# A change to a kernel

A Trainium2 kernel in raw Bass. Each change is traced through the code before it is run; then its result is given, and at the end why.

## The inputs

From the reference program:

~~~python
D_MODEL = 1024
BATCH = 1
SEQ = 512
DEPTH = 2
DEC_BATCH = 8
DEC_SEQ = 1
PAST_LEN = 512
PAGE_SIZE = 128
D_MIX = D_MODEL
ATTN_WIDTH = D_MIX // 2
CONV_CH = D_MIX - ATTN_WIDTH
HEAD_DIM = 64
N_HEADS = ATTN_WIDTH // (2 * HEAD_DIM)
N_SUB = 2 * N_HEADS
V_DIM = 2 * HEAD_DIM
ROT_DIM = HEAD_DIM // 4
ROPE_THETA = 500000.0
CONV_W = 31
CONV_BUF = CONV_W - 1
N_GROUPS = 4
EXP_PER_GROUP = 4
N_EXPERTS = N_GROUPS * EXP_PER_GROUP
TOP_K = 2
D_EXPERT = D_MODEL // 2
Q_BLOCK = 128
EPS = 1e-6
D_IN = 3 * ATTN_WIDTH + 2 * CONV_CH
kernel_name = 'hymba_diffattn_conformer_hiermoe_step'
_drawn_inputs = setup_inputs
def setup_inputs(seed: int = 0) -> dict:
    key = jax.random.key(seed)
    ks = jax.random.split(key, 32)
    f = jnp.float32
    n_pages = PAST_LEN // PAGE_SIZE
    n_phys = (DEC_BATCH * n_pages * 5) // 4
    nrm = lambda k, shape, s: jax.random.normal(k, shape, f) * s
    perm = jax.random.permutation(ks[5], n_phys)[:DEC_BATCH * n_pages]
    return {
        'x_prompt': nrm(ks[0], (BATCH, SEQ, D_MODEL), 1.0),
        'x_sample': nrm(ks[1], (DEC_BATCH, DEC_SEQ, D_MODEL), 1.0),
        'cache_k': nrm(ks[2], (DEPTH, n_phys, PAGE_SIZE, N_SUB, HEAD_DIM), 1.0),
        'cache_v': nrm(ks[3], (DEPTH, n_phys, PAGE_SIZE, N_HEADS, V_DIM), 1.0),
        'state_conv': nrm(ks[4], (DEPTH, DEC_BATCH, CONV_BUF, CONV_CH), 0.5),
        'page_table': perm.reshape(DEC_BATCH, n_pages).astype(jnp.int32),
        'norm1_g': 1.0 + nrm(ks[6], (DEPTH, D_MODEL), 0.02),
        'w_in': nrm(ks[7], (DEPTH, D_MODEL, D_IN), D_MODEL ** -0.5),
        'q_norm_g': 1.0 + nrm(ks[8], (DEPTH, HEAD_DIM), 0.02),
        'k_norm_g': 1.0 + nrm(ks[9], (DEPTH, HEAD_DIM), 0.02),
        'lam_q1': nrm(ks[10], (DEPTH, HEAD_DIM), 0.1),
        'lam_k1': nrm(ks[11], (DEPTH, HEAD_DIM), 0.1),
        'lam_q2': nrm(ks[12], (DEPTH, HEAD_DIM), 0.1),
        'lam_k2': nrm(ks[13], (DEPTH, HEAD_DIM), 0.1),
        'subln_g': 1.0 + nrm(ks[14], (DEPTH, V_DIM), 0.02),
        'conv_w': nrm(ks[15], (DEPTH, CONV_W, CONV_CH), CONV_W ** -0.5),
        'conv_b': nrm(ks[16], (DEPTH, CONV_CH), 0.02),
        'conv_ln_g': 1.0 + nrm(ks[17], (DEPTH, CONV_CH), 0.02),
        'conv_ln_b': nrm(ks[18], (DEPTH, CONV_CH), 0.02),
        'w_out': nrm(ks[19], (DEPTH, D_MIX, D_MODEL), D_MIX ** -0.5),
        'norm2_g': 1.0 + nrm(ks[20], (DEPTH, D_MODEL), 0.02),
        'w_router_group': nrm(ks[21], (DEPTH, D_MODEL, N_GROUPS), D_MODEL ** -0.5),
        'w_router_expert': nrm(ks[22], (DEPTH, D_MODEL, N_EXPERTS), D_MODEL ** -0.5),
        'w_gate': nrm(ks[23], (DEPTH, N_EXPERTS, D_MODEL, D_EXPERT), D_MODEL ** -0.5),
        'w_up': nrm(ks[24], (DEPTH, N_EXPERTS, D_MODEL, D_EXPERT), D_MODEL ** -0.5),
        'w_down': nrm(ks[25], (DEPTH, N_EXPERTS, D_EXPERT, D_MODEL), D_EXPERT ** -0.5),
    }
def setup_inputs(seed=0):
    import zlib
    import numpy as np
    out = dict(_drawn_inputs(seed))
    spreads = {}
    factors = {'subln_g': 15.433,
     'conv_ln_g': 7.567,
     'conv_ln_b': 16.23,
     'q_norm_g': 4.775,
     'lam_q1': 2.728,
     'lam_k1': 3.981,
     'norm2_g': 7.205}
    for name, (base, spread) in spreads.items():
        noise = np.random.default_rng([zlib.crc32(name.encode()), seed]).standard_normal(out[name].shape)
        drawn = base * np.exp(spread * noise) if base else spread * noise
        out[name] = __import__('jax').numpy.asarray(drawn.astype(out[name].dtype))
    for name, factor in factors.items():
        out[name] = (out[name] * factor).astype(out[name].dtype)
    return out
~~~

## The kernel

This version passes the check below. Parts that the changes do not touch are left out, as marked.

~~~python
import math
from contextlib import ExitStack
import numpy as np
import concourse.bass as bass
from concourse import mybir
ALU = mybir.AluOpType
ACT = mybir.ActivationFunctionType
AX = mybir.AxisListType.X
F32 = mybir.dt.float32
BF16 = mybir.dt.bfloat16
I32 = mybir.dt.int32
U32 = mybir.dt.uint32
P = 128
D = 1024
KC = D // P
SEQ, DEC = 512, 8
# ... lines 17 to 20 left out
HEADS, SUBS, HD, VD = 4, 8, 64, 128
AW = 512
PAGES = 4
N_PHYS = 40
PAST = PAGES * P
# ... lines 26 to 34 left out
SCALE = HD ** -0.5
# ... lines 36 to 73 left out
def const_layout():
    at, out = 0, {}
    for name, width in (("ident", P), ("before", P), ("ones", P), ("causal", P), ("iota", P),
                        ("cos", TILES * ROT), ("sin", TILES * ROT), ("own_seq", DEC * SUBS),
# ... lines 78 to 85 left out
def const_table():
# ... lines 87 to 106 left out
    b, h = np.arange(DEC), np.arange(SUBS)
    own = np.zeros((DEC, DEC, SUBS))
    own[b, b, :] = 1
    put("own_seq", own)
    put("row_seq", own.transpose(1, 2, 0).reshape(DEC * SUBS, DEC))
    pair = np.zeros((DEC, SUBS, DEC, HEADS))
# ... lines 113 to 115 left out
    put("pair", pair.reshape(DEC * SUBS, DEC * HEADS))
# ... lines 117 to 148 left out
def hybrid_step(nc, a, o, x_rows, xn_rows):
# ... lines 150 to 162 left out
    with ExitStack() as ctx:
# ... lines 164 to 169 left out
        ring = sb("ring", [P, SLOTS, KC * AW])
        w_last = sb("w_last", [P, KC * AW])
        v_rows = sb("v_rows", [P, TILES, AW])
        qk_t = sb("qk_t", [P, 2, HEADS, AW])
        u_t = sb("u_t", [P, CH, BUF + SEQ])
        conv = sb("conv", [P, CH, TOK])
        probs = sb("probs", [P, 4, AW])
# ... lines 177 to 182 left out
        pages = x[:, 0:4, :].rearrange("p t n -> p (t n)").rearrange("p (s n) -> p s n", n=AW)
        half4 = x[:, 4, :].rearrange("p (s n) -> p s n", n=AW)
        sig_rows = half4
        q_rep = half4
        att_t = half4
        qk_prod = w_last[:, :].rearrange("p (s g n) -> p s g n", s=2, g=PAGES)
# ... lines 189 to 199 left out
        s_dec = u_t[0:DEC * SUBS, 3, 0:PAST + 1]
# ... lines 201 to 212 left out
        lam_vec = qk_flat[:, 3072:3072 + 4 * HD].rearrange("p (s n) -> p s n", n=HD)
# ... lines 214 to 216 left out
        head_rows = sb("head_rows", [P, 2, HD])
# ... lines 218 to 223 left out
        sc_dec = sb("sc_dec", [P, PAGES, DEC * SUBS])
# ... lines 225 to 233 left out
        sn = sb("sn", [DEC, SUBS])
        sn_x = sb("sn_x", [DEC, DEC * SUBS])
        c_dec = u_t[0:DEC * SUBS, 2, BUF:BUF + 40]
        wide_flat = feat[:, 4:6, :].rearrange("p s n -> p (s n)")[:, 0:DEC * PAGES * DEC * HEADS]
        a_wide = wide_flat.rearrange("p (b g n) -> p b g n", b=DEC, g=PAGES)
# ... lines 239 to 261 left out
        pt = sb("pt", [1, DEC * PAGES], I32)
# ... lines 263 to 272 left out
        slots.append(feat[:, :, :].rearrange("p k n -> p (k n)")[:, 0:KC * AW])
# ... lines 274 to 276 left out
        page_in = [sem(f"page_in{s}") for s in range(8)]
        k_used = sem("k_used")
# ... lines 279 to 310 left out
        rep_ok = sem("rep_ok")
        prod_read = sem("prod_read")
# ... lines 313 to 404 left out
        def _(sp):
# ... lines 406 to 423 left out
            with sp.Fori(0, DEPTH) as l:
# ... lines 425 to 429 left out
                for s, u in enumerate((3, 4, 0, 1, 2)):
                    unit(w_in[bass.ds(l, 1), :, :, u * AW:(u + 1) * AW], s, 0, l)
                unit(w_out[bass.ds(l, 1), :, 0:4, :], 5, 0, l)
                def page(cache, s, i):
                    n = sp.value_load(pt[0:1, bass.ds(i, 1)], min_val=0, max_val=N_PHYS - 1)
                    sp.dma_start(pages[:, s, :], cache[bass.ds(l * N_PHYS + n, 1)].rearrange("a p n -> p (a n)"))\
                        .then_inc(page_in[s], 16)
# ... lines 437 to 440 left out
                with sp.Fori(1, 4) as g:
                    for half in range(2):
                        sp.wait_ge(k_used, l * 8 + g * 2 + (half - 1))
                        sp.sem_inc(tick, 1)
                        for j in range(4):
                            page(cache_k, half * 4 + j, g * 8 + (half * 4 + j))
                for half in range(2):
                    sp.wait_ge(k_used, l * 8 + 7 + half)
                    sp.sem_inc(tick, 1)
                    for j in range(4):
                        page(cache_v, half * 4 + j, half * 4 + j)
                sp.wait_ge(prod_read, l * 8 + 10)
# ... lines 453 to 455 left out
                with sp.Fori(1, 4) as g:
                    for half in range(2):
                        sp.wait_ge(v_used, l * 8 + g * 2 + (half - 1))
                        sp.sem_inc(tick, 1)
                        for j in range(4):
                            page(cache_v, half * 4 + j, g * 8 + (half * 4 + j))
# ... lines 462 to 491 left out
                with sp.If(n_spill > 0):
                    sp.wait_ge(dn_ps, l * UNITS + UNITS)
                    sp.sem_inc(tick, 1)
                    with sp.Fori(0, n_spill) as i:
# ... lines 496 to 510 left out
        def _(pe):
# ... lines 512 to 517 left out
            with pe.Fori(0, DEPTH) as l:
# ... lines 519 to 538 left out
                for c in range(CH):
                    if c >= 2:
                        pe.wait_ge(u_ok, l * CH + c - 1)
                    for half in range(2):
                        if c == 0:
                            pe.wait_ge(slot_in[half], l * 16 * loads_of(half) + 16)
                        main, smp = bank[2 * (c % 2) + half], bank[4 + c % 2][:, half * DEC:(half + 1) * DEC]
                        for k in range(KC):
                            w = ring[:, half, k * AW + c * P:k * AW + (c + 1) * P]
                            pe.matmul(main[:, :], w, feat[:, k, 0:SEQ], start=(k == 0), stop=(k == KC - 1))
                            mm = pe.matmul(smp, w, feat[:, k, SEQ:TOK], start=(k == 0), stop=(k == KC - 1))
                        if c == CH - 1:
                            mm.then_inc(slot_used[half], 1)
# ... lines 552 to 562 left out
                def qkv(i):
# ... lines 564 to 571 left out
                    for k in range(KC):
                        for j in range(3):
                            if i == 0 and k == 0:
                                pe.wait_ge(slot_in[2 + j], l * 16 * loads_of(2 + j) + 16)
                            mm = pe.matmul(dst[j][rows_at(t, j), :], feat[:, k, cols(t)],
                                           ring[:, 2 + j, k * AW:(k + 1) * AW], start=(k == 0), stop=(k == KC - 1))
                            if i == TILES - 1 and k == KC - 1:
                                mm.then_inc(slot_used[2 + j], 1)
                    if i == TILES - 1:
                        pe.wait_ge(rep_ok, l * DEC + 6)
# ... lines 582 to 591 left out
                def spread(b):
# ... lines 593 to 595 left out
                    else:
                        pe.wait_ge(rep_ok, l * DEC + b)
# ... lines 598 to 663 left out
                def sampled_scores():
                    pe.wait_ge(dec_in, l + 1)
                    pe.sem_inc(pe_tick, 1)
                    for g in range(PAGES):
                        turn(bank[5][0:DEC * SUBS, g * P:(g + 1) * P], sc_dec[:, g, :], P)
                    pe.matmul(bank[7][0:DEC * SUBS, 0:1], sn_x[:, :], ones[0:DEC, 0:1], start=True, stop=True)\
                        .then_inc(dec_s, 1)
                def sampled_weights():
                    pe.wait_ge(dec_c, l + 1)
                    for g in range(PAGES):
# ... lines 674 to 681 left out
                def sampled_values(b):
                    for j in range(PAGES):
                        slot = (b % 2) * PAGES + j
                        pe.wait_ge(page_in[slot], l * 128 + (b // 2) * 16 + 80)
                        mm = pe.matmul(bank[5][32 * j:32 * j + DEC * HEADS, :], a_wide[:, b, j, :], pages[:, slot, :],
                                       start=(b == 0 and j > 0), stop=(b == DEC - 1))
                    mm.then_inc(v_used, 1)
                pe.wait_ge(rep_ok, l * DEC + DEC)
# ... lines 690 to 740 left out
                def project(t, ks):
# ... lines 742 to 755 left out
                    for k in ks:
                        w = ring[:, 5, :] if k < 4 else w_last
                        for j in range(2):
                            mm = pe.matmul(bank[2 * (t % 2) + j][rows_at(t, j), :], feat[:, k, cols(t)],
                                           w[:, (k % 4) * D + j * AW:(k % 4) * D + (j + 1) * AW],
# ... lines 761 to 879 left out
                with pe.If(n_spill > 0):
                    pe.wait_ge(y_ok, l * 2 * UNITS + 2 * UNITS + 1)
                    pe.sem_inc(pe_tick, 1)
                    with pe.Fori(0, n_spill) as i:
# ... lines 884 to 914 left out
        def _(act):
# ... lines 916 to 918 left out
            with act.Fori(0, DEPTH) as l:
# ... lines 920 to 924 left out
                act.dma_start(head_rows[:, :, :].rearrange("p s n -> p (s n)"),
                              a["heads"][at_l, 0:2 * HD].to_broadcast([P, 2 * HD])).then_inc(params_in, 16)
                act.dma_start(lam_vec.rearrange("p s n -> p (s n)"),
                              a["heads"][at_l, 2 * HD:].to_broadcast([P, 4 * HD])).then_inc(params_in, 16)
# ... lines 929 to 942 left out
                for t in (0, 1, SAMPLE):
                    n = rows_of[t]
                    junk = feat[0:n, 2 * (t % 2):2 * (t % 2) + 2, 0:AW]
                    last = act.activation(junk, x[0:n, t, :].rearrange("p (s n) -> p s n", s=2), ACT.Square,
# ... lines 947 to 962 left out
                    act.activation(u_new, bank[6][0:DEC, :], ACT.Copy).then_inc(ut_ok, 1)
                    act.wait_ge(ut_ok, l + 1)
                    act.dma_start(o["conv_prompt"][at_l].rearrange("a b w c -> (a b w) c"), u_last).then_inc(u_out, 16)
                    act.dma_start(o["conv_sample"][at_l].rearrange("a b w c -> (a b) w c")[:, BUF - 1, :], u_new)\
                        .then_inc(u_out, 16)
                    act.dma_start(o["conv_sample"][at_l].rearrange("a b w c -> (a b) w c")[:, 0:BUF - 1, :],
                                  a["state_conv"][at_l].rearrange("a b w c -> (a b) w c")[:, 1:BUF, :])\
                        .then_inc(u_out, 16)
                def squares(i):
                    t = order[i]
                    n = rows_of[t]
                    act.wait_ge(qkv_ps, l * TILES + i + 1)
                    if i >= 1:
                        act.wait_ge(qsq_read, l * TILES + i)
                    else:
                        act.wait_ge(st_ps, l + 1)
                    for j in range(2):
                        for h in range(SUBS):
                            act.activation(qk_sq[0:n, j, h * HD:(h + 1) * HD],
                                           bank[2 * (i % 2) + j][rows_at(t, j), h * HD:(h + 1) * HD], ACT.Square,
                                           accum_out=ss[0:n, SUBS * j + h:SUBS * j + h + 1])
                    act.drain()
                    root(rs[0:n, 0:16], ss[0:n, 0:16], 1.0 / HD, n).then_inc(qsq_ok, 1)
                    act.activation(v_rows[0:n, t, :], bank[4][rows_at(t, 2), :], ACT.Copy).then_inc(v_ok, 1)
                    act.wait_ge(v_ok, l * TILES + i + 1)
                    dst = v_sample[at_l] if t == SAMPLE else v_prompt[at_l][:, t]
                    act.dma_start(dst.rearrange("a p n -> (a p) n"), v_rows[0:n, t, :]).then_inc(v_out, 16)
                def keys_out(i):
                    t = order[i]
                    n = rows_of[t]
                    act.wait_ge(qk_ok, l * TILES + i + 1)
                    dst = k_sample[at_l] if t == SAMPLE else k_prompt[at_l][:, t]
                    act.dma_start(dst.rearrange("a p n -> (a p) n"), qk_rows[0:n, 1, :]).then_inc(k_out, 16)
                    if i >= 1:
                        act.wait_ge(qkt_ps, l * SAMPLE + i)
                        if i == 1:
                            act.wait_ge(u_out, l * 48 + 48)
                        for j in range(2):
                            last = act.activation(qk_t[:, j, :, cols(t)],
                                                  bank[5 + j][:, :].rearrange("p (h n) -> p h n", h=HEADS), ACT.Copy)
                        last.then_inc(qkt_ok, 1)
                def replicate(b):
                    act.wait_ge(rep_ps, l * DEC + b + 1)
                    if b >= 2:
                        act.wait_ge(k_used, l * DEC + b - 1)
                    act.activation(q_rep[:, b % 2, :], bank[7][:, :], ACT.Copy).then_inc(rep_ok, 1)
                squares(0)
                keys_out(0)
                squares(1)
                replicate(0)
                rows_of_u()
                replicate(1)
                for i in range(2, TILES):
                    squares(i)
                    replicate(2 * i - 2)
                    keys_out(i - 1)
                    if i < 4:
                        replicate(2 * i - 1)
                replicate(7)
                keys_out(TILES - 1)
                def exps(n):
                    qt, h = items[n]
                    width = (qt + 1) * P
                    act.wait_ge(max_ok, l * 16 + n + 1)
                    if n == 0:
                        act.wait_ge(k_out, l * 80 + 80)
                    if n >= 2:
                        act.wait_ge(at_ps, l * 16 + n - 1)
                    for j in range(2):
                        last = act.activation(probs[:, 2 * (n % 2) + j, 0:width], bank[2 * (n % 2) + j][:, 0:width],
                                              ACT.Exp, bias=mx[:, n % 2, j:j + 1], scale=SCALE,
                                              accum_out=zs[:, n % 2, j:j + 1])
                    last.then_inc(exp_ok, 1)
                def weights_out(n):
                    qt, h = items[n]
                    width = (qt + 1) * P
                    act.wait_ge(at_ps, l * 16 + n + 1)
                    if n == 0:
                        act.wait_ge(k_used, l * DEC + DEC)
                    if n >= 2:
                        act.wait_ge(pv_ps, l * 16 + n - 1)
                    act.activation(att_t[:, n % 2, 0:width], bank[4][:, 0:width], ACT.Copy).then_inc(at_ok, 1)
                def heads_out(qt):
                    act.wait_ge(ot_ps, l * SAMPLE + qt + 1)
                    act.activation(feat[:, 0:HEADS, cols(qt)], bank[7][:, :].rearrange("p (h n) -> p h n", h=HEADS),
                                   ACT.Copy, scale=vec[:, SUB + 1:SUB + 2]).then_inc(ot_ok, 1)
                exps(0)
                exps(1)
                for n in range(16):
                    weights_out(n)
                    if n + 2 < 16:
                        exps(n + 2)
                    if n == 6:
                        act.wait_ge(dec_m, l + 1)
                        act.activation(s_dec, s_dec, ACT.Exp, bias=small[0:DEC * SUBS, 9:10], scale=SCALE,
                                       accum_out=small[0:DEC * SUBS, 10:11]).then_inc(dec_e, 1)
                    if n % 4 == 2 and n > 4:
                        heads_out(n // 4 - 1)
                act.wait_ge(dec_o, l + 1)
                act.wait_ge(xc_ok, l * 2 + 2)
                for c in range(CH):
                    last = act.activation(feat[:, 4 + c, :], conv[:, c, :], ACT.Square)
                last.then_inc(csq_ok, 1)
                act.activation(o_wide, bank[5][:, :], ACT.Copy).then_inc(dec_w, 1)
                act.wait_ge(var_ps, l + 1)
                act.activation(rs_conv[:, 0:SEQ], bank[2][:, :], ACT.Sqrt, bias=cs("eps"), scale=1.0 / AW)
                act.activation(rs_conv[:, SEQ:TOK], bank[3][:, 0:DEC], ACT.Sqrt, bias=cs("eps"), scale=1.0 / AW)\
                    .then_inc(std_ok, 1)
                heads_out(SAMPLE - 1)
                act.wait_ge(cn_ok, l + 1)
                for c in range(CH):
                    last = act.activation(feat[:, 4 + c, :], conv[:, c, :], ACT.Silu, bias=vec[:, LB + c:LB + c + 1],
                                          scale=vec[:, LG + c:LG + c + 1])
                last.then_inc(cat_ok, 1)
                for t in range(TILES):
                    n = rows_of[t]
                    if t >= 1:
                        act.drain()
                    act.wait_ge(x2_ok, l * TILES + t + 1)
                    act.activation(qk_t[0:n, 0, 0:2, :], x[0:n, t, :].rearrange("p (s n) -> p s n", s=2), ACT.Square,
                                   accum_out=ss[0:n, t:t + 1])
                    act.drain()
                    root(rs[0:n, t:t + 1], ss[0:n, t:t + 1], 1.0 / D, n).then_inc(sq2_ok, 1)
                    act.dma_start(x_rows[t * P:t * P + n, :], x[0:n, t, :]).then_inc(rows_out, 16)
                    act.wait_ge(xn2_ok, l * TILES + t + 1)
                    act.dma_start(xn_rows[t * P:t * P + n, :], x[0:n, t, :]).then_inc(rows_out, 16)
                act.wait_ge(r_d, l * 2 + 1)
                act.activation(pick[:, 2, 0:TILES * GROUPS], pick[:, 1, 0:TILES * GROUPS], ACT.Exp).then_inc(r_e, 1)
                act.wait_ge(r_d, l * 2 + 2)
                act.activation(few[:, 7, :], few[:, 6, :], ACT.Exp).then_inc(r_e, 1)
                def silu(u):
                    act.wait_ge(gu_ps, l * UNITS + u + 1)
                    act.activation(hid[:, u % 2, :], bank[2 + 2 * (u % 2)][:, :], ACT.Silu).then_inc(silu_ok, 1)
                def hidden_out(u):
                    act.wait_ge(ht_ps, l * UNITS + u + 1)
                    act.activation(hid_t[:, u % 2, :, :], bank[6][:, :].rearrange("p (c n) -> p c n", c=FC), ACT.Copy)\
                        .then_inc(ht_ok, 1)
                def y_half(u):
                    act.wait_ge(dn_ps, l * UNITS + u + 1)
                    act.wait_ge(y_add, adds_before(l, max(u - 1, 0)))
                    act.activation(ye[:, u % 2, 0:F], bank[0][:, :], ACT.Copy, scale=gate[:, u:u + 1])\
                        .then_inc(y_ok, 1)
                act.wait_ge(idx_ok, l + 1)
                silu(0)
                for u in range(UNITS):
                    hidden_out(u)
                    if u + 1 < UNITS:
                        silu(u + 1)
                    y_half(u)
                act.wait_ge(spill_ok, l + 1)
                act.sem_inc(act_tick, 1)
                n_spill = act.value_load(sp_i[0:1, 0:1], min_val=0, max_val=MAX_SPILL)
                before = act.value_load(sp_i[0:1, 1:2], min_val=0, max_val=DEPTH * MAX_SPILL)
                with act.If(n_spill > 0):
                    with act.Fori(0, n_spill) as i:
                        m = act.snap(before + i)
                        act.wait_ge(sp_gu, m + 1)
                        act.activation(hid[:, 0, :], bank[2][:, :], ACT.Silu).then_inc(sp_silu, 1)
                        act.wait_ge(sp_ht, m + 1)
                        act.activation(hid_t[:, 0, :, :], bank[6][:, :].rearrange("p (c n) -> p c n", c=FC), ACT.Copy)\
                            .then_inc(sp_htok, 1)
                        act.wait_ge(sp_dn, m + 1)
                        act.activation(ye[:, 0, 0:F], bank[0][:, :], ACT.Copy, scale=gate[:, UNITS:UNITS + 1])\
                            .then_inc(sp_y, 1)
        @block.gpsimd
        def _(pool):
            pool.dma_start(x_rows[0:SEQ, :], a["x_prompt"].rearrange("b s d -> (b s) d")).then_inc(y_add, 16)
            pool.dma_start(x_rows[TOK:TOK + P, :], a["x_prompt"].rearrange("b s d -> (b s) d")[0:P, :])\
# ... lines 1131 to 1146 stand in the diff
                def gather(e):
                    b = e % 2
                    if e >= 2:
                        pool.wait_ge(xt_ps, l * 2 * UNITS + 2 * (e - 2) + 2)
                        pool.sem_inc(pool_tick, 1)
                    pool.indirect_dma_start(out=xe[:, b, :], out_offset=None, in_=xn_rows[:, :],
                                            in_offset=bass.IndirectOffsetOnAxis(ap=rows_g[:, e:e + 1], axis=0),
                                            bounds_check=TOK - 1, oob_is_err=False).then_inc(xe_in[b], 16)
                def add_rows(e):
                    b = e % 2
                    pool.wait_ge(y_ok, l * 2 * UNITS + 2 * e + 3)
                    for i, rows in enumerate(halves_of(e)):
                        pool.wait_ge(y_add, adds_before(l, e) + 16 * i)
                        pool.sem_inc(pool_tick, 1)
                        n, at = (P, UNITS + 1 + e) if i else (rows.stop, e)
                        pool.indirect_dma_start(out=x_rows[:, :],
                                                out_offset=bass.IndirectOffsetOnAxis(ap=rows_g[0:n, at:at + 1], axis=0),
                                                in_=ye[0:n, b, :], in_offset=None, compute_op=ALU.add)\
                            .then_inc(y_add, 16)
                gather(0)
                gather(1)
                gather(2)
                for e in range(UNITS):
                    if e + 3 < UNITS:
                        gather(e + 3)
                    add_rows(e)
                pool.wait_ge(y_add, adds_before(l, UNITS))
                pool.wait_ge(spill_ok, l + 1)
                pool.sem_inc(pool_tick, 1)
                n_spill = pool.value_load(sp_i[0:1, 0:1], min_val=0, max_val=MAX_SPILL)
                before = pool.value_load(sp_i[0:1, 1:2], min_val=0, max_val=DEPTH * MAX_SPILL)
                with pool.If(n_spill > 0):
                    with pool.Fori(0, n_spill) as i:
                        m = pool.snap(before + i)
                        pool.wait_ge(sp_rows, m + 1)
                        pool.sem_inc(pool_tick, 1)
                        pool.indirect_dma_start(
                            out=xe[:, 0, :], out_offset=None, in_=xn_rows[:, :],
                            in_offset=bass.IndirectOffsetOnAxis(ap=rows_g[:, UNITS:UNITS + 1], axis=0),
                            bounds_check=TOK - 1, oob_is_err=False).then_inc(sp_xe, 16)
                        pool.wait_ge(sp_y, m * 2 + 2)
                        pool.sem_inc(pool_tick, 1)
                        pool.indirect_dma_start(
                            out=x_rows[:, :],
                            out_offset=bass.IndirectOffsetOnAxis(ap=rows_g[:, UNITS:UNITS + 1], axis=0),
                            in_=ye[:, 0, :], in_offset=None, compute_op=ALU.add).then_inc(sp_add, 16)
                        pool.wait_ge(sp_add, m * 16 + 16)
                pool.sem_inc(params_go, 1)
                pool.sem_inc(layer_go, 1)
        @block.vector
        def _(v):
            def tt(out, in0, in1, op):
                return v.tensor_tensor(out, in0, in1, op)
# ... lines 1200 to 1215 left out
            v.sem_inc(prod_read, 2)
# ... lines 1217 to 1220 left out
            with v.Fori(0, DEPTH) as l:
                v.wait_ge(x_in, l * 32 + 32)
                for t in (2, 3):
                    v.tensor_tensor_reduce(out=feat[:, 2 * t:2 * t + 2, 0:AW],
# ... lines 1225 to 1238 left out
                v.tensor_tensor_reduce(out=qk_prod[:, 0, 0, 0:HD], in0=lam_vec[:, 0, :], in1=lam_vec[:, 1, :],
                                       scale=1.0, scalar=0.0, op0=ALU.mult, op1=ALU.add, accum_out=small[:, 0:1])
                v.tensor_tensor_reduce(out=qk_prod[:, 0, 1, 0:HD], in0=lam_vec[:, 2, :], in1=lam_vec[:, 3, :],
# ... lines 1242 to 1260 left out
                def convolve(c, first=0, last=(TAPS - 1) // TAPS_STEP):
# ... lines 1262 to 1267 left out
                    with v.Fori(first, last) as g:
                        for i in range(TAPS_STEP):
                            w = g * TAPS_STEP + (i + 1)
                            v.scalar_tensor_tensor(acc, u_t[:, c, bass.ds(w, SEQ)], conv_w[:, c, bass.ds(w, 1)], acc,
                                                   ALU.mult, ALU.add)
                            v.drain()
                def convolve_two(c, first, last):
                    v.drain()
                    if first == 0:
                        for k in (c, c + 1):
                            v.tensor_scalar(conv[:, k, 0:SEQ], u_t[:, k, 0:SEQ], conv_w[:, k, 0:1],
                                            vec[:, CB + k:CB + k + 1], ALU.mult, ALU.add)
                        v.drain()
                    with v.Fori(first, last) as g:
                        for i in range(PAIR_STEP):
                            w = g * PAIR_STEP + (i + 1)
                            for k in (c, c + 1):
                                v.scalar_tensor_tensor(conv[:, k, 0:SEQ], u_t[:, k, bass.ds(w, SEQ)],
                                                       conv_w[:, k, bass.ds(w, 1)], conv[:, k, 0:SEQ], ALU.mult, ALU.add)
                            v.drain()
                def rows_norm(i):
                    t = order[i]
                    n = rows_of[t]
                    v.wait_ge(qsq_ok, l * TILES + i + 1)
                    v.reciprocal(rs[0:n, 0:16], rs[0:n, 0:16])
                    v.drain()
                    if i >= 1:
                        v.wait_ge(k_out, l * 80 + 16 * i)
                    if i >= 2:
                        v.wait_ge(qkt_ps, l * SAMPLE + i - 1)
                    for j in range(2):
                        last = tt(qk_rows[0:n, j, :].rearrange("p (h d) -> p h d", d=HD),
                                  bank[2 * (i % 2) + j][rows_at(t, j), :].rearrange("p (h d) -> p h d", d=HD),
                                  rs[0:n, 8 * j:8 * j + 8].unsqueeze(2).to_broadcast([n, SUBS, HD]), ALU.mult)
                    last.then_inc(qk_free, 1)
                    v.drain()
                    for j in range(2):
                        q4 = qk_rows[0:n, j, :].rearrange("p (h d) -> p h d", d=HD)
                        tt(q4, q4, head_rows[0:n, j:j + 1, :].to_broadcast([n, SUBS, HD]), ALU.mult)
                    v.drain()
                    both = qk_rows[0:n, :, :].rearrange("p s (h d) -> p (s h) d", d=HD)
                    x1, x2 = both[:, :, 0:ROT], both[:, :, ROT:2 * ROT]
                    tab = [cs(name)[0:n, t * ROT:(t + 1) * ROT].unsqueeze(1).to_broadcast([n, 16, ROT])
                           for name in ("cos", "sin")]
                    r = [rope[0:n, j, :].rearrange("p (h d) -> p h d", d=ROT) for j in range(4)]
                    tt(r[0], x1, tab[0], ALU.mult)
                    tt(r[1], x2, tab[1], ALU.mult)
                    tt(r[2], x2, tab[0], ALU.mult)
                    tt(r[3], x1, tab[1], ALU.mult)
                    v.drain()
                    tt(x1, r[0], r[1], ALU.subtract)
                    tt(x2, r[2], r[3], ALU.add)
# ... lines 1320 to 1329 stand in the diff
                    .then_inc(st_ok, 1)
                glu(0)
                convolve(0)
                glu(1)
                glu(2)
                convolve(1, 0, 1)
                glu(3)
                convolve(1, 1)
                v.drain()
                v.wait_ge(st_ps, l + 1)
                for c in range(CH):
                    y = conv[:, c, SEQ:TOK]
                    v.tensor_scalar(y, u_smp[:, c, :], conv_w[:, c, BUF:TAPS], vec[:, CB + c:CB + c + 1],
                                    ALU.mult, ALU.add)
                    v.drain()
                    last = tt(y, y, bank[7][:, c * DEC:(c + 1) * DEC], ALU.add)
                last.then_inc(conv_ok, 1)
                rows_norm(0)
                v.tensor_copy(q_smp, qk_rows[0:DEC, 0, :]).then_inc(q_smp_ok, 1)
                tt(qk_new, qk_rows[0:DEC, 0, :], qk_rows[0:DEC, 1, :], ALU.mult)
                v.drain()
                v.tensor_reduce(sn[:, :], qk_new.rearrange("p (h d) -> p h d", d=HD), AX, ALU.add)
                v.drain()
                tt(sn_x[:, :].rearrange("p (b h) -> p b h", h=SUBS),
                   sn[:, :].unsqueeze(1).to_broadcast([DEC, DEC, SUBS]),
                   cs("own_seq", DEC).rearrange("p (b h) -> p b h", h=SUBS), ALU.mult)
                convolve_two(2, 0, 1)
                rows_norm(1)
                convolve_two(2, 1, 2)
                rows_norm(2)
                score_sums(0)
                score_sums(1)
                convolve_two(2, 2, 3)
                rows_norm(3)
                score_sums(2)
                score_sums(3)
                rows_norm(4)
                score_sums(4)
                score_sums(5)
                v.drain().then_inc(conv_ok, 1)
                def softmax_a(n):
                    qt, h = items[n]
                    width = (qt + 1) * P
                    v.wait_ge(s_ps, l * 16 + n + 1)
                    if n >= 2:
                        v.wait_ge(exp_ok, l * 16 + n - 1)
                    for j in range(2):
                        blk = bank[2 * (n % 2) + j][:, qt * P:width]
                        tt(blk, blk, cs("causal"), ALU.add)
                    v.drain()
                    for j in range(2):
                        v.tensor_reduce(mx[:, n % 2, 2 + j:3 + j], bank[2 * (n % 2) + j][:, 0:width], AX, ALU.max)
# ... lines 1382 to 1391 left out
                    v.drain()
                    p0, p1 = probs[:, 2 * (n % 2), 0:width], probs[:, 2 * (n % 2) + 1, 0:width]
                    v.scalar_tensor_tensor(p0, p1, tmp[:, 2:3], p0, ALU.mult, ALU.add).then_inc(a_ok, 1)
                def finish_rows(qt):
                    o3 = o_rows.rearrange("p (h n) -> p h n", h=HEADS)
                    v.drain()
                    v.wait_ge(pv_ps, l * 16 + 4 * qt + 4)
                    if qt >= 1:
                        v.wait_ge(ot_ps, l * SAMPLE + qt)
                    tt(o3, bank[6][:, :].rearrange("p (h n) -> p h n", h=HEADS),
                       rz[:, qt % 2, :].unsqueeze(2).to_broadcast([P, HEADS, P]), ALU.mult).then_inc(o_ok, 1)
                    v.drain()
                    tt(o_sq, o_rows, o_rows, ALU.mult)
                    v.drain()
                    v.tensor_reduce(ss[:, 0:4], o_sq.rearrange("p (h n) -> p h n", h=HEADS), AX, ALU.add)
                    v.drain()
                    rsqrt(rs[:, 0:4], ss[:, 0:4], 4, 1.0 / VD)
                    tt(o3, o3, rs[:, 0:4].unsqueeze(2).to_broadcast([P, HEADS, P]), ALU.mult).then_inc(o_ok, 1)
                R = DEC * SUBS
                def centre():
                    v.wait_ge(mean_ps, l * 2 + 1)
                    v.scalar_tensor_tensor(conv[:, :, 0:SEQ], bank[7][:, :].unsqueeze(1).to_broadcast([P, CH, SEQ]),
                                           -1.0 / AW, conv[:, :, 0:SEQ], ALU.mult, ALU.add).then_inc(xc_ok, 1)
                def centre_sampled():
                    v.wait_ge(mean_ps, l * 2 + 2)
                    v.scalar_tensor_tensor(conv[:, :, SEQ:TOK],
                                           bank[7][:, 0:DEC].unsqueeze(1).to_broadcast([P, CH, DEC]),
                                           -1.0 / AW, conv[:, :, SEQ:TOK], ALU.mult, ALU.add).then_inc(xc_ok, 1)
                def sampled_max():
                    v.memset(wide_flat, 0.0)
                    v.wait_ge(dec_s, l + 1)
                    v.tensor_copy(s_dec[:, 0:PAST], bank[5][0:R, :])
                    v.tensor_copy(s_dec[:, PAST:PAST + 1], bank[7][0:R, 0:1])
                    v.drain()
                    v.tensor_reduce(small[0:R, 8:9], s_dec, AX, ALU.max)
                    v.drain()
                    v.tensor_scalar(small[0:R, 9:10], small[0:R, 8:9], -SCALE, None, ALU.mult).then_inc(dec_m, 1)
                def sampled_combine():
                    v.wait_ge(dec_e, l + 1)
                    v.reciprocal(small[0:R, 11:12], small[0:R, 10:11])
                    v.tensor_scalar(small[0:R, 12:13], cs("odd", R), small[0:R, 4:5], cs("even", R), ALU.mult, ALU.add)
                    v.drain()
                    tt(small[0:R, 13:14], small[0:R, 12:13], small[0:R, 11:12], ALU.mult)
                    v.tensor_scalar(c_dec[:, 32:40], cs("row_seq", R), s_dec[:, PAST:PAST + 1], None, ALU.mult)
                    v.drain()
                    v.tensor_scalar(c_dec[:, 0:32], cs("pair", R), small[0:R, 13:14], None, ALU.mult).then_inc(dec_c, 1)
                def sampled_weights_out():
                    v.wait_ge(dec_a, l + 1)
                    for b in range(DEC):
                        own = slice(b * HEADS, (b + 1) * HEADS)
                        v.tensor_copy(a_wide[:, b, :, own], bank[5][:, 0:P].rearrange("p (g n) -> p g n", g=PAGES)[:, :, own])
                    v.tensor_copy(a_new[:, :], bank[5][0:DEC, P:P + 32]).then_inc(dec_ok, 1)
                    v.memset(u_t[:, 3, 0:BUF], 0.0)
                v.wait_ge(ut_ps, l + 1)
                softmax_a(0)
                softmax_a(1)
                for n in range(16):
                    softmax_b(n)
                    if n + 2 < 16:
                        softmax_a(n + 2)
                    if n == 2:
                        score_sums(6)
                    if n == 3:
                        score_sums(7)
                        v.drain().then_inc(dec_in, 1)
                    if n == 6:
                        sampled_max()
                    if n == 7:
                        sampled_combine()
                    if n == 8:
                        sampled_weights_out()
                    if n == 12:
                        centre()
                    if n == 14:
                        centre_sampled()
                    if n % 4 == 0 and n >= 4:
                        finish_rows(n // 4 - 1)
                finish_rows(SAMPLE - 1)
                v.wait_ge(std_ok, l + 1)
                v.reciprocal(rs_conv, rs_conv)
                v.drain()
                tt(conv[:, :, :], conv[:, :, :], rs_conv.unsqueeze(1).to_broadcast([P, CH, TOK]), ALU.mult)\
                    .then_inc(cn_ok, 1)
                v.wait_ge(dec_t, l + 1)
                for h in range(HEADS):
                    v.tensor_copy(o_dec[:, 0, h * DEC:(h + 1) * DEC], bank[4][:, h * 32 + h:(h + 1) * 32:HEADS])
                v.drain()
                tt(o_dec[:, 1, :], o_dec[:, 0, :], o_dec[:, 0, :], ALU.mult).then_inc(dec_q, 1)
                v.wait_ge(dec_r, l + 1)
                rsqrt(o_dec[:, 2, :], bank[5][:, 0:32], 32, 1.0 / VD)
                tt(o_dec[:, 0, :], o_dec[:, 0, :], o_dec[:, 2, :], ALU.mult)
                v.drain()
                v.tensor_scalar(feat[:, 0:HEADS, SEQ:TOK], o_dec[:, 0, :].rearrange("p (h b) -> p h b", h=HEADS),
                                vec[:, SUB + 1:SUB + 2], None, ALU.mult).then_inc(dec_f, 1)
                v.wait_ge(x_again, l * 32 + 32)
                def turned(t):
                    n = rows_of[t]
                    for g in range(2):
                        v.wait_ge(turn2_ps, l * 10 + 2 * t + g + 1)
                        b = bank[4 + g][:, :].rearrange("p (c n) -> p c n", c=4)[:, :, 0:n]
                        tt(feat[:, 4 * g:4 * g + 4, cols(t)], b,
                           vec[:, G2 + 4 * g:G2 + 4 * g + 4].unsqueeze(2).to_broadcast([P, 4, n]), ALU.mult)\
                            .then_inc(feat2_ok, 1)
                for t in range(TILES):
                    n = rows_of[t]
                    v.wait_ge(wo_ps, l * TILES + t + 1)
                    for j in range(2):
                        xs = x[0:n, t, j * AW:(j + 1) * AW]
                        tt(xs, xs, bank[2 * (t % 2) + j][rows_at(t, j), :], ALU.add)
                    v.drain().then_inc(x2_ok, 1)
                    v.wait_ge(sq2_ok, l * TILES + t + 1)
                    v.reciprocal(rs[0:n, t:t + 1], rs[0:n, t:t + 1])
                    v.drain()
                    v.wait_ge(rows_out, l * 160 + 32 * t + 16)
                    v.tensor_scalar(x[0:n, t, :], x[0:n, t, :], rs[0:n, t:t + 1], None, ALU.mult).then_inc(xn2_ok, 1)
                    turned(t)
                    if t == 0:
                        v.memset(logit[:, SAMPLE, :], 0.0)
                        v.memset(chosen[:, TILES * EXPERTS:], 0.0)
# ... lines 1511 to 1521 left out
                def first_max(values, top, hit, scratch):
                    v.tensor_reduce(few[:, top, :], values, AX, ALU.max)
# ... lines 1524 to 1528 left out
                    v.tensor_reduce(few[:, 15, :], scratch, AX, ALU.min)
# ... lines 1530 to 1545 left out
                v.tensor_reduce(el, pick[:, 5, :].rearrange("p (t g j) -> p t j g", t=TILES, g=GROUPS), AX, ALU.add)
# ... lines 1547 to 1554 left out
                v.tensor_reduce(few[:, 3, :], grid(2), AX, ALU.add)
# ... lines 1556 to 1595 left out
                v.tensor_reduce(ranks[:, 1, :], rival, AX, ALU.add)
# ... lines 1597 to 1604 left out
                v.tensor_reduce(ranks[:, 3, :], rival, AX, ALU.add)
                v.tensor_reduce(few[:, 14, :], t16[4], AX, ALU.add)
# ... lines 1607 to 1612 left out
                v.tensor_reduce(key_s[:, :, :], moved, AX, ALU.add)
# ... lines 1614 to 1637 left out
                for u in range(UNITS):
                    if u >= 2:
                        v.wait_ge(idx_ps, l * UNITS + u - 1)
                    for q, rows in zip(places_of(u), halves_of(u)):
                        wide = [P, TILES, rows.stop - rows.start]
                        last = tt(hot[:, u % 2, :, rows], cs("iota")[:, rows].unsqueeze(1).to_broadcast(wide),
                                  key_s[:, :, q:q + 1].to_broadcast(wide), ALU.is_equal)
                    last.then_inc(hot_ok, 1)
# ... lines 1646 to 1690 left out
                for what, at in ((cs("expert_of"), 2), (cs("spill_j"), 10), (place_of[:, :], 20)):
                    tt(spill_b, spill_a, what.unsqueeze(1).to_broadcast([P, S, n_pairs]), ALU.mult)
                    v.drain()
                    v.tensor_reduce(sp_f[:, at:at + S], spill_b, AX, ALU.add)
# ... lines 1695 to 1704 left out
                with v.If(n_spill > 0):
                    with v.Fori(0, n_spill) as i:
# ... lines 1707 to 1731 left out
_OUTS = [("y_prompt", (1, SEQ, D)), ("y_sample", (DEC, 1, D)), ("k_prompt", (DEPTH, 1, SEQ, SUBS, HD)),
         ("v_prompt", (DEPTH, 1, SEQ, HEADS, VD)), ("conv_prompt", (DEPTH, 1, BUF, AW)),
         ("k_sample", (DEPTH, DEC, 1, SUBS, HD)), ("v_sample", (DEPTH, DEC, 1, HEADS, VD)),
         ("conv_sample", (DEPTH, DEC, BUF, AW))]
# ... lines 1736 to 1758 left out
~~~

## The check

Each version is built for the chip and then run in the instruction-level simulator with its race detector on. The run must end, and the outputs must be finite and agree with the reference within bounds. A version can fail by a data race, a semaphore race, a deadlock, NaN or inf, wrong values, a read of memory that it has not written, or a refusal by the build. The simulator fills memory that was never written with NaN and refuses most reads of bytes that still belong to an earlier tile.

## Change 1, to the kernel above

~~~diff
--- before.py
+++ after.py
@@ -1131,16 +1131,6 @@
                 .then_inc(y_add, 16)
             pool.wait_ge(start_in, 48)
             with pool.Fori(0, DEPTH) as l:
-                with pool.Fori(0, 4) as g:
-                    for half in range(2):
-                        for j in range(4):
-                            pool.wait_ge(page_in[half * 4 + j], l * 128 + g * 16 + 16)
-                        pool.wait_ge(rep_ok, l * DEC + g * 2 + (half + 1))
-                        pool.wait_ge(prod_read, l * DEC + g * 2 + (half + 1))
-                        pool.tensor_tensor(
-                            qk_prod[:, half, :, :], pages[:, half * 4:half * 4 + 4, :],
-                            q_rep[:, half:half + 1, :].to_broadcast([P, PAGES, AW]), ALU.mult)\
-                            .then_inc(k_used, 1)
                 pool.wait_ge(rows_out, l * 160 + 160)
                 pool.wait_ge(idx_ok, l + 1)
                 pool.sem_inc(pool_tick, 1)
@@ -1320,10 +1310,15 @@
                     v.drain().then_inc(qk_ok, 1)
                     v.engine_nop().then_inc(qsq_read, 1)
                 def score_sums(b):
-                    v.wait_ge(k_used, l * DEC + b + 1)
-                    for g in range(PAGES):
-                        last = v.tensor_reduce(sc_dec[:, g, b * SUBS:(b + 1) * SUBS],
-                                               qk_prod[:, b % 2, g, :].rearrange("p (h d) -> p h d", d=HD), AX, ALU.add)
+                    half = b % 2
+                    for j in range(PAGES):
+                        v.wait_ge(page_in[half * PAGES + j], l * 128 + (b // 2) * 16 + 16)
+                    v.wait_ge(rep_ok, l * DEC + b + 1)
+                    tt(qk_prod[:, half, :, :], pages[:, half * PAGES:half * PAGES + PAGES, :],
+                       q_rep[:, half:half + 1, :].to_broadcast([P, PAGES, AW]), ALU.mult).then_inc(k_used, 1)
+                    v.drain()
+                    last = v.tensor_reduce(sc_dec[:, :, b * SUBS:(b + 1) * SUBS],
+                                           qk_prod[:, half, :, :].rearrange("p g (h d) -> p g h d", d=HD), AX, ALU.add)
                     last.then_inc(prod_read, 1)
                 v.wait_ge(params_in, l * 16 * N_PARAM_DMAS + 16 * N_PARAM_DMAS)
                 tt(state[:, :, :], state[:, :, :], state_w.unsqueeze(1).to_broadcast([4 * BUF, 2, AW]), ALU.mult)\
~~~

### Trace

1. The diff, hunk by hunk.
 - Hunk 1 (gpsimd): removes the `Fori(0, 4)` block. It waited on `page_in[0..7]`, `rep_ok` and `prod_read`, wrote `qk_prod[:, half]` from `pages` and `q_rep`, and raised `k_used` eight times per layer. Its neighbours become `pool.wait_ge(start_in, 48)` and `pool.wait_ge(rows_out, l * 160 + 160)`.
 - Hunk 2 (vector): `score_sums(b)` no longer waits on `k_used`. It waits on four `page_in` semaphores and on `rep_ok`, multiplies into `qk_prod[:, half]`, raises `k_used`, drains, and makes one reduce into `sc_dec[:, :, b*8:(b+1)*8]` in place of four. It still raises `prod_read`.

2. Shapes. `qk_prod` views `w_last` `[P, 4096]` as `[P, 2, 4, 512]`, so `qk_prod[:, half]` is `[P, 4, 512]`. `pages[:, half*4:half*4+4, :]` is `[P, 4, 512]`, and `q_rep[:, half:half+1, :]` broadcasts to `[P, 4, 512]`. All three are SBUF operands of a VectorE `tensor_tensor` and start at partition 0, so the two inputs start in one quadrant. The reduce reads `[P, 4, 8, 64]` over the last axis into `[P, 4, 8]`. Another reduce, `pick[:, 5, :]` with "p t j g", has the same rank. No refusal appears here.

3. Page counts. For b = 0, `page_in[0..3] >= l*128 + 16`. For b = 5, half 1, `page_in[4..7] >= l*128 + 48`. For b = 7 the value is l*128 + 64. The removed code had `l*128 + g*16 + 16` with g = b // 2, which gives the same numbers. `rep_ok >= l*8 + b + 1` likewise equals the old `g*2 + half + 1`. The constants carry over.

4. WAR on `qk_prod`. The old producer waited on `prod_read` with two increments in advance from `v.sem_inc(prod_read, 2)`. Now the product of b and the reduce of b-2 are on one queue. Is the reduce of b-2 finished before the product of b overwrites the same half? Between them stand the product of b-1, `v.drain()` and the reduce of b-1, so that drain separates the two. The RAW from product to reduce has its own `v.drain()`. Both close.

5. Who depends on `k_used` now? Its only printed producer is `score_sums(b)` on the vector queue, so increment number b+1 arrives when that queue has reached `score_sums(b)`. The printed consumers are:
 - sp: `sp.wait_ge(k_used, l * 8 + g * 2 + (half - 1))` and `l * 8 + 7 + half`.
 - act: `replicate(b)` for b >= 2, with `act.wait_ge(k_used, l * DEC + b - 1)`; and `weights_out(0)` with `l * DEC + DEC`.
 Previously gpsimd could raise the first counts whether or not the vector queue had reached `score_sums(0)`. That independence is gone, so each engine's order has to be walked.

6. The act queue in layer 0, in issue order: `squares(0)`, `keys_out(0)`, `squares(1)`, `replicate(0)`, `rows_of_u()`, `replicate(1)`. Then loop i = 2: `squares(2)`, `replicate(2)`, `keys_out(1)`, `replicate(3)`. Then i = 3: `squares(3)`, `replicate(4)`, `keys_out(2)`, `replicate(5)`. Then i = 4: `squares(4)`, `replicate(6)`, `keys_out(3)`. Then `replicate(7)` and `keys_out(4)`. `replicate(2)` needs `k_used >= 1`; `replicate(3)` needs 2; `replicate(7)` needs 6.

7. The vector queue in layer 0: `rows_norm(0)`, the `sn` work, `convolve_two(2, 0, 1)`, `rows_norm(1)`, `convolve_two(2, 1, 2)`, `rows_norm(2)`, `score_sums(0)`, `score_sums(1)`, `convolve_two(2, 2, 3)`, `rows_norm(3)` and so on. The first `k_used` increment therefore comes only after `rows_norm(2)`.

8. What does `rows_norm(2)` wait for? `v.wait_ge(qsq_ok, 3)` comes from `squares(2)`, which stands before `replicate(2)` on act. Then `if i >= 1: v.wait_ge(k_out, l * 80 + 16 * i)` gives `k_out >= 32`. `k_out` rises by 16 in each `keys_out`, through `act.dma_start(dst..., qk_rows[0:n, 1, :]).then_inc(k_out, 16)`. `keys_out(0)` gives 16 and `keys_out(1)` gives 32. So `rows_norm(2)` needs the DMA that `keys_out(1)` issues.

9. `keys_out(1)` stands behind `replicate(2)` on act, and `replicate(2)` is held at `act.wait_ge(k_used, 1)`. The instruction that raises `k_used` to 1 is the product in `score_sums(0)`, behind `rows_norm(2)` on vector. The cycle is:
 - vector at `k_out >= 32` waits for act to issue `keys_out(1)`;
 - act at `k_used >= 1` waits for vector to issue `score_sums(0)`.
 Each wait stands in its own engine's instruction stream ahead of what the other needs. No schedule changes that.

10. Could `k_used` hold a starting credit, as `prod_read` does? The lines with any such increment are not all printed, but the values show the scheme. `sp` waits for `k_used >= 1` at g = 1, half = 0 before reloading pages 0..3, which product 0 must have read. `replicate(2)` waits for 1 before overwriting `q_rep[:, 0]`, which product 0 must have read. The removed vector wait was `l * DEC + b + 1`. A credit of one would let each of these pass without its product, so the count starts at zero.

11. Did the old version escape this? Gpsimd's first product needed `page_in[0..3] >= 16`, `rep_ok >= 1` and `prod_read >= 1`, the last met by the advance of 2. None depends on `rows_norm(2)`, so `k_used` reached 1 and 2 and act passed `replicate(2)` and `replicate(3)`. The third product needed `prod_read >= 3`, from `score_sums(0)`, which follows `rows_norm(2)`. By then `keys_out(1)` could issue. `replicate(4)` needs `k_used >= 3`, before `keys_out(2)`, and `rows_norm(3)` needs `k_out >= 48`, but `score_sums(0)` precedes `rows_norm(3)`. The old order is live and matches the finding.

12. Remaining places. Gpsimd without the block goes on to wait for `rows_out >= 160`, which act never reaches. The sp page reloads stop at `k_used >= 1` also. For races or uninitialised reads in the new accesses: the first new access is the product in `score_sums(0)`, which is never issued, so such a fault cannot be met first. The waits act and vector reach before the stall are unchanged.

13. Weighing. Shapes, constants and the buffer hazards on `qk_prod` hold. The certain fault is the cycle in layer 0 between `k_out >= 32` in `rows_norm(2)` and `k_used >= 1` in `replicate(2)`. It comes before any new instruction runs, and it lies on every schedule. The forecast is that act and vector stall for ever in the first layer.

Verdict before the run: it deadlocks (chance of passing: 2 in 100).

### Result

The version deadlocked.

~~~text
DeadlockException: Deadlock detected!
simulate(): machine quiescent with 10 timeline(s) still parked — deadlock:
  Core 0: ACT waits for DVE, DVE waits for ACT.
  The program has branches, so an instruction said to be still to come may never run.
  Core 0: ACT is stuck at I-3582 (Activation, kernel.py:1008): k_used (Sem133) is 0 and must be >= 1. DVE I-4983 (TensorTensor, kernel.py:1189) would add 1, but comes 20 instructions after I-4954, where DVE is stuck; 7 more instructions would add to it.
  Core 0: DVE is stuck at I-4954 (EventSemaphore, just before kernel.py:1189): k_out (Sem161) is 16 and must be >= 32. ACT I-3490 (DMACopy, kernel.py:995) adds 16 on each pass of its loop, and ACT is stuck in that loop at I-3582; 4 more instructions would add to it.
  Core 0: PL is stuck at I-4114 (RegisterAlu, just before kernel.py:1142): rows_out (Sem205) is 0 and must be >= 160. ACT I-3870 (DMACopy, kernel.py:1086) would add 16, but comes 193 instructions after I-3582, where ACT is stuck; 9 more instructions would add to it.
  Core 0: SP is stuck at I-283 (EventSemaphore, just before kernel.py:434): k_used (Sem133) is 0 and must be >= 1. DVE I-4983 (TensorTensor, kernel.py:1189) would add 1, but comes 20 instructions after I-4954, where DVE is stuck; 7 more instructions would add to it.
  Core 0: PE is stuck at I-1679 (Matmult, kernel.py:598): rep_ok (Sem166) is 2 and must be >= 3. ACT I-3525 (Activation, kernel.py:1008) adds 1 on each pass of 
~~~

## Trying a fix

Step 9 found the cycle: ACT at `k_used` 0 of 1, DVE at `k_out` 16 of 32. Each product must precede the vector wait it feeds; the slip recurs at `rows_norm(3)`, `rows_norm(4)` and, through `weights_out(0)`, in the softmax loop.

~~~diff
--- before.py
+++ after.py
@@ -1352,14 +1352,14 @@
                 rows_norm(1)
                 convolve_two(2, 1, 2)
-                rows_norm(2)
                 score_sums(0)
                 score_sums(1)
+                rows_norm(2)
                 convolve_two(2, 2, 3)
-                rows_norm(3)
                 score_sums(2)
                 score_sums(3)
-                rows_norm(4)
+                rows_norm(3)
                 score_sums(4)
                 score_sums(5)
+                rows_norm(4)
                 v.drain().then_inc(conv_ok, 1)
                 def softmax_a(n):
@@ -1439,4 +1439,6 @@
                     v.memset(u_t[:, 3, 0:BUF], 0.0)
                 v.wait_ge(ut_ps, l + 1)
+                score_sums(6)
+                score_sums(7)
                 softmax_a(0)
                 softmax_a(1)
@@ -1445,8 +1447,5 @@
                     if n + 2 < 16:
                         softmax_a(n + 2)
-                    if n == 2:
-                        score_sums(6)
                     if n == 3:
-                        score_sums(7)
                         v.drain().then_inc(dec_in, 1)
                     if n == 6:
~~~

`replicate(1)`, `replicate(3)` and `replicate(5)` precede the `squares` calls that `rows_norm(2)`, `rows_norm(3)` and `rows_norm(4)` need, so the moved products bring no new cycle there. `score_sums(7)` now feeds `weights_out(0)` before softmax needs `exps(2)`. Counts stay; `prod_read` still reaches 10. The risk is left-out PE order before `replicate(7)` and a first run of the new product and reduce. A pass is likely. Chance of passing: 88 in 100.

The patched version passed the check.

The run bears out that the patched program completes in the simulator; it was not run on a chip. The patch cures the fault and keeps the multiply on vector. It adds ordering: `rows_norm(2)` now also waits for the pages of the first two products. The odd sums `score_sums(1)`, `score_sums(3)` and `score_sums(5)` could likely stay behind the norms. No hunk was tested alone, so the need for the softmax move rests on the code.

## Why change 1 failed

The rule comes from the code: each engine meets its waits in program order, so a raise of a semaphore must not stand behind a wait that needs the raise. Before the change the gpsimd queue stood outside both orders and raised the first counts itself. The same rule covers the softmax loop. A chip would hang too: the Trainium skill's page on debugging hangs names an unsatisfiable set of semaphore waits as a cause.

The trace in hindsight. The forecast was right, and steps 6 to 9 decided it. Step 10 argued the zero start of `k_used` although lines are left out; the message's value settles it. The trace is incomplete: it stopped at the first cycle and did not follow the same order to `rows_norm(3)` and `rows_norm(4)`. Step 5 listed `weights_out(0)` with `l * DEC + DEC`, but no step followed that count to `score_sums(7)`, so the cycle through `exp_ok` was missed: `softmax_a(4)` needs `exps(2)`, which follows `weights_out(0)`. The patched version has none of these cycles. The waits of gpsimd on `rows_out` and of sp on `k_used` in step 12 are confirmed as consequences.

To carry over. When work that raises a semaphore moves from one engine's queue to another's, walk every waiter of that semaphore, up to its last count, against what now stands ahead of each increment in the new queue. Continue past the first cycle, since a later count may close another.
